# A change to a kernel

A Trainium2 kernel in raw Bass. Each change is traced through the code before it is run; then its result is given, and at the end why.

## The inputs

From the reference program:

~~~python
D_MODEL = 1024
BATCH = 1
SEQ = 256
DEPTH = 2
CHUNK = 64
N_BRANCH = 4
BR_WIDTH = D_MODEL // 4
POOL_WINDOWS = (2, 4, 8, 16)
POOL_GROUPS = len(POOL_WINDOWS)
POOL_GW = BR_WIDTH // POOL_GROUPS
DIFF_HEADS = 4
DIFF_QK_DIM = BR_WIDTH // (2 * DIFF_HEADS)
DIFF_V_DIM = 2 * DIFF_QK_DIM
ROPE_THETA = 10000.0
Q_BLOCK = 128
CONV_WIDTH = 31
SGU_LEN = 128
SGU_GROUPS = 4
SGU_GW = BR_WIDTH // SGU_GROUPS
D_FF = 2816
N_EXPERTS = 8
TOP_K = 2
D_FF_EXPERT = 3584
N_DENSE = (DEPTH + 1) // 2
N_MOE = DEPTH // 2
EPS = 1e-6
NEG_INF = -1e30
IN_A = BR_WIDTH
IN_Q = DIFF_HEADS * 2 * DIFF_QK_DIM
IN_K = DIFF_HEADS * 2 * DIFF_QK_DIM
IN_V = DIFF_HEADS * DIFF_V_DIM
IN_C = 2 * BR_WIDTH
IN_D = 2 * BR_WIDTH
D_IN = IN_A + IN_Q + IN_K + IN_V + IN_C + IN_D
kernel_name = "hybrid_gated_pool_diffattn_conv_sgu_moe"
~~~

The reference program's inputs, by name, type and shape:

~~~text
x: float32 [1, 256, 1024]
norm1_g: float32 [2, 1024]
w_in: float32 [2, 1024, 2048]
w_gate: float32 [2, 1024, 4096]
b_gate: float32 [2, 4096]
w_branch: float32 [2, 4, 256, 1024]
w_out: float32 [2, 1024, 1024]
pool_w: float32 [2, 4, 64, 64]
pool_scale: float32 [2, 256]
attn_qn_g: float32 [2, 32]
attn_kn_g: float32 [2, 32]
lam_q1: float32 [2, 32]
lam_k1: float32 [2, 32]
lam_q2: float32 [2, 32]
lam_k2: float32 [2, 32]
attn_subln_g: float32 [2, 64]
conv_w: float32 [2, 31, 256]
conv_b: float32 [2, 256]
conv_ln_g: float32 [2, 256]
conv_ln_b: float32 [2, 256]
sgu_ln_g: float32 [2, 256]
sgu_ln_b: float32 [2, 256]
sgu_w: float32 [2, 4, 128, 128]
sgu_b: float32 [2, 4, 128]
norm2_g: float32 [2, 1024]
ffn_w1: float32 [1, 1024, 2816]
ffn_w3: float32 [1, 1024, 2816]
ffn_w2: float32 [1, 2816, 1024]
moe_router: float32 [1, 1024, 8]
moe_w1: float32 [1, 8, 1024, 3584]
moe_w3: float32 [1, 8, 1024, 3584]
moe_w2: float32 [1, 8, 3584, 1024]
~~~

## The kernel

This version passes the check below. Parts that the changes do not touch are left out, as marked.

~~~python
import math
from contextlib import ExitStack
import numpy as np
import concourse.bass as bass
from concourse import mybir
F32 = mybir.dt.float32
F32R = mybir.dt.float32r
I32 = mybir.dt.int32
ALU = mybir.AluOpType
ACT = mybir.ActivationFunctionType
AX = mybir.AxisListType.X
P = 128
D = 1024
T = 256
TT = T // P
KT = D // P
L = 2
# ... lines 18 to 33 left out
HI = 3
LO = 3
LO_AHEAD = 2
CAP = 128
MU = 512
S_MOE = FE // MU
# ... lines 40 to 43 left out
HEAD = 2
LEAD = 2
FEW = 64
# ... lines 47 to 61 left out
C_ID, C_TRI, C_COS, C_SIN, C_INV, C_IOTA = 0, 128, 256, 288, 320, 832
# ... lines 63 to 67 left out
def shape_constants():
# ... lines 69 to 81 left out
    for t in range(TT):
        c[:, C_TOK + t] = np.arange(P * t, P * t + P)
    by_count = list(SMALL) + [p for p in range(1, E) if p not in SMALL] + [0]
    c[:, C_TIE:C_TIE + E] = np.arange(E) / 16 + np.where(np.arange(E) == HEAD, 2 * T, 0)
# ... lines 86 to 91 stand in the diff
        self.units, self.index = [], {}
        self.split, self.splits = {}, []
        self.acc_units = 0
    def job(self, key, bank):
        self.jobs[key] = (bank, self.uses[bank])
        self.uses[bank] += 1
    def unit(self, key, used):
        n = len(self.units)
        self.index[key] = n
# ... lines 101 to 107 left out
def make_plan():
# ... lines 109 to 124 left out
    for l in range(L):
# ... lines 126 to 145 left out
        p.job(("var", l), 3)
        for i in BR_ORDER:
            for q in range(4):
                p.job(("br", l, i, q), 4 + q)
            p.unit(("branch", l, i), ("ready", ("br", l, i, 3)))
        for b in range(4):
            p.job(("y", ("out", l), b), b)
        for u in range(4):
            p.unit(("out", l, u), ("ready", ("y", ("out", l), 3)) if u == 3 else p.acc())
# ... lines 155 to 160 stand in the diff
    p.job("logits", 0)
    p.job("places", 1)
    p.job("most", 6)
    return p
# ... lines 165 to 170 left out
SEQ = step_order()
# ... lines 172 to 184 left out
        self.first = {key: 2 * n for n, key in enumerate(self.loads)}
        self.halves = 2 * len(self.loads)
        self.whole = {self.first[("h1", i, 0)] + WHOLE_Q for i in range(STEPS) if is_few(i) and SEQ[i][1] in WHOLE_STEPS}
        self.split = [m for m in range(self.halves) if m not in self.whole]
# ... lines 189 to 191 left out
def trunk_kernel(nc, x, norm1_g, w_in, w_gate, b_gate, w_branch, w_out, pool_w, pool_scale,
# ... lines 193 to 195 left out
    plan = make_plan()
    ex = Experts()
    lam_init = [0.8 - 0.6 * math.exp(-0.3 * l) for l in range(L)]
    with ExitStack() as ctx:
        def sb(name, shape, dt=F32):
            return ctx.enter_context(nc.sbuf_tensor(name, shape, dt))
        def sem(name):
            return ctx.enter_context(nc.semaphore(name))
        bank = [ctx.enter_context(nc.psum_tensor(f"bank{b}", [P, 512], F32)) for b in range(8)]
        ring = sb("ring", [P, SLOTS, 2048])
        x_tok = sb("x_tok", [P, TT, D])
        shared8k = sb("shared8k", [P, 2048])
        xn = shared8k[:, :].rearrange("p (t d) -> p t d", t=TT)
# ... lines 209 to 232 left out
        rms = sb("rms", [P, TT])
        rstd = sb("rstd", [P, TT])
# ... lines 235 to 240 left out
        ident = const[:, C_ID:C_ID + P]
# ... lines 242 to 281 left out
        crms = sb("crms", [P, T])
# ... lines 283 to 300 left out
        sil = qk_raw[:, :, :, :].rearrange("p t i c -> p t (i c)")
# ... lines 302 to 316 left out
        ones = sb("ones", [P, P])
# ... lines 318 to 385 left out
        ready = [sem(f"bank{b}_ready") for b in range(8)]
        drained = [sem(f"bank{b}_drained") for b in range(8)]
# ... lines 388 to 400 left out
        ones_set = sem("ones_set")
        eps_set = sem("eps_set")
        bd_zero = sem("bd_zero")
        ws_lower = sem("ws_lower")
        x_part = sem("x_part")
        rms_ready = sem("rms_ready")
# ... lines 407 to 412 stand in the diff
        all_lo = sem("all_lo")
        act_ready = sem("act_ready")
        y_hi_ready = sem("y_hi_ready")
        y_ready = sem("y_ready")
        m_hi_ready = sem("m_hi_ready")
# ... lines 418 to 423 stand in the diff
        rot_ready = sem("rot_ready")
        z_shifted = sem("z_shifted")
        z_rooted = sem("z_rooted")
# ... lines 427 to 460 left out
        def wait_free(pe, key):
            b, n = plan.jobs[key]
            if n > 0:
                pe.wait_ge(drained[b], n)
        def wait_ready(eng, key):
            b, n = plan.jobs[key]
            eng.wait_ge(ready[b], n + 1)
        def wait_drained(eng, key):
            b, n = plan.jobs[key]
            eng.wait_ge(drained[b], n + 1)
        def bank_of(key):
            return bank[plan.jobs[key][0]]
        def signals(ins, sems, key):
            ins.then_inc(sems[plan.jobs[key][0]], 1)
# ... lines 475 to 483 left out
        def wait_hi(eng, m):
            eng.wait_ge(hi_ready[m % HI], m // HI + 1)
        def wait_lo(eng, m):
            eng.wait_ge(lo_ready[m % LO], m // LO + 1)
        def split_hi(m):
            raw = wait_raw(nc.scalar, plan.splits[m])
# ... lines 490 to 542 left out
        def drams(key):
# ... lines 544 to 556 left out
            _, which, s = key
# ... lines 558 to 560 left out
        def expert_drams(key, expert):
            kind, i, j = key
            e, s = SEQ[i]
            at = bass.ds(expert(e), 1)
# ... lines 565 to 570 left out
        def _(sp):
            def wait_freed(n):
                if n in plan.split:
                    wait_lo(sp, plan.split[n])
                else:
                    wait_used(sp, n)
            for t in range(TT):
                sp.dma_start(x_tok[:, t, :], x[0, P * t:P * t + P, :]).then_inc(x_loaded[t], 16)
            units = len(plan.units)
            for n in range(units):
                if n >= SLOTS:
                    wait_freed(n - SLOTS)
                if n == 0:
                    sp.dma_start(ring[:, 0, EARLY], drams(plan.units[0][0])[:, EARLY]).then_inc(first_loaded, 16)
                    sp.dma_start(ring[:, 0, LATE], drams(plan.units[0][0])[:, LATE]).then_inc(loaded[0], 16)
                    continue
                sp.dma_start(ring[:, n % SLOTS, :], drams(plan.units[n][0])).then_inc(loaded[n % SLOTS], 16)
                if n == 2:
                    sp.dma_start(const[:, P:C_N], table[:, P:C_N]).then_inc(const_loaded, 16)
                    sp.dma_start(par_rows[PC_CW:PC, :, :], conv_w.rearrange("l t (h p) -> (t h) l p", p=P)).then_inc(rows_loaded, 16)
                    for c0, c, rows in ((PC_BG, 32, b_gate), (PC_PS, 2, pool_scale), (PC_CB, 2, conv_b), (PC_CG, 2, conv_ln_g),
                                        (PC_CBB, 2, conv_ln_b)):
                        sp.dma_start(par_rows[c0:c0 + c, :, :], rows.rearrange("l (k p) -> k l p", p=P)).then_inc(rows_loaded, 16)
            sp.wait_ge(merged_ready, 4 * L)
            sp.dma_start(g_row, norm2_g[L - 1, :].partition_broadcast(P)).then_inc(g_row_loaded, 16)
            values = {0: HEAD}
            def expert(e):
                if e not in values:
                    sp.wait_ge(perm_ready, 1)
                    values[e] = sp.value_load(perm_i[0:1, e:e + 1], min_val=0, max_val=E - 1)
                return values[e]
            for n, key in enumerate(ex.loads):
                j = n % RAW
                if n == RAW:
# ... lines 605 to 611 stand in the diff
                    for m in (2 * (n - RAW), 2 * (n - RAW) + 1):
                        if m in ex.whole:
                            sp.wait_ge(half_used, m + 1)
                        else:
                            wait_half_lo(sp, m)
                elif j >= MORE:
                    wait_freed(max(u for u in range(units) if u % SLOTS == j - MORE))
                sp.dma_start(raw_of(n), expert_drams(key, expert)).then_inc(raw_loaded[j], 16)
            sp.wait_ge(x_stored, 16 * TT)
        @block.gpsimd
        def _(pool):
            pool.memset(ident, 1.0).then_inc(ident_ones, 1)
            pool.wait_ge(ident_ones, 1)
            for sign in (1, -1):
                ins = pool.affine_select(out=ident, in_=ident, compare_op=ALU.is_ge, fill=0.0, base=0, pattern=[[-sign, P]],
                                         channel_multiplier=sign)
                if sign == 1:
                    ins.then_inc(ident_ones, 1)
                    pool.wait_ge(ident_ones, 2)
                else:
                    ins.then_inc(ident_set, 1)
# ... lines 633 to 636 left out
            pool.memset(ones[:, :], 1.0).then_inc(ones_set, 1)
# ... lines 638 to 667 left out
            for e in range(E):
# ... lines 669 to 678 left out
                pool.indirect_dma_start(out[0], bass.IndirectOffsetOnAxis(ap=slot_token[slots, e:e + 1], axis=0),
                                        y_slot[e % 2][slots, :], None, compute_op=ALU.add).then_inc(scattered, 16)
            pool.wait_ge(scattered, 16 * E)
        @block.tensor
        def _(pe):
            def transposes(key, pairs):
                wait_free(pe, key)
                for o, i in pairs:
                    n = i.shape[0]
                    last = pe.transpose(o, i, ident[0:n, 0:n])
                signals(last, ready, key)
            def norm_transposes(l, which):
# ... lines 691 to 697 stand in the diff
                            last = pe.transpose(bank_of((which, l, j))[:, T * (k % 2) + P * t:T * (k % 2) + P * t + P],
# ... lines 699 to 715 stand in the diff
                signals(last, ready, key)
            def tok_unit(key, ukey, k_guard=None):
                if plan.index[ukey] == 0:
                    w, wl = (part[:, 0, :].rearrange("p (k c) -> p k c", k=KT) for part in (w_hi, w_lo))
                else:
                    w, wl = parts(pe, ukey, "p (k c) -> p k c", KT)
                wait_free(pe, key)
                for t in range(TT):
                    for k in range(KT):
                        if plan.index[ukey] == 0 and t == 0 and k == 0:
# ... lines 726 to 738 stand in the diff
                else:
                    w, wl = parts(pe, ukey, "p (k d) -> p k d", 2)
                for t in range(TT):
                    for n in range(2):
                        b = 2 * t + n
# ... lines 744 to 749 stand in the diff
                                last = pe.matmul(bank[b][:, :], lhs(k, t), w[:, k, cols], start=start, stop=stop)
                            else:
                                last = three(bank[b][:, :], lhs(k, t), (w[:, k, cols], wl[:, k, cols]), start, stop)
                        if final:
                            signals(last, ready, ("y", ykey, b))
                if not final:
                    last.then_inc(acc_unit_used, 1)
            def ffn(key, steps, k_guard=None):
                for s in range(steps + 1):
# ... lines 759 to 764 stand in the diff
                                 lambda k, t: tuple(a[:, (s - 1) % 2, T * k + P * t:T * k + P * t + P] for a in (act_hi, act_lo)),
                                 s == 1, s == steps)
            def scores(l, qb):
                for b in range(4):
# ... lines 769 to 870 left out
            for l in range(L):
# ... lines 872 to 892 left out
                pe.wait_ge(merged_ready, 4 * l + 1)
                acc_unit(("out", l, 0), ("out", l), lambda k, t: merged[:, k, P * t:P * t + P], True, False)
                for u in range(1, 4):
# ... lines 896 to 904 stand in the diff
                pe.wait_ge(x_part, 4 * (2 * L - 2) + j + 1)
                transposes(("xT", j), [(bank_of(("xT", j))[:, P * k:P * k + P], x_tok[:, t, 512 * h + P * k:512 * h + P * k + P])
                                       for k in range(4)])
            wait_free(pe, "logits")
            pe.wait_ge(router_scaled, 1)
            for t in range(TT):
                for k in range(KT):
# ... lines 912 to 918 left out
            pe.wait_ge(ones_set, 1)
# ... lines 920 to 963 left out
            def outer_few(i, amid=None):
                first, final = SEQ[i][1] == 0, SEQ[i][1] == S_MOE - 1
# ... lines 966 to 1017 left out
            def tell_slots(e):
                pe.wait_ge(pick_ready, e + 1)
                at = slice(2, 4) if e == 1 else slice(0, 2)
# ... lines 1021 to 1047 left out
            def gathered_experts():
                for i in range(STEPS + 1):
# ... lines 1050 to 1058 left out
                            inner_few("h1", i, tile, 4, e if s == 0 else None)
                        else:
                            inner("h1", i, [(tile, 4)], ex.rank.get, e if s == 0 else None)
# ... lines 1062 to 1071 left out
                            inner_few("h3", i, tile, 6)
                        else:
                            inner("h3", i, [(tile, 6)], ex.rank.get)
# ... lines 1075 to 1087 left out
                    if i >= 1:
# ... lines 1089 to 1092 left out
                        amid = None
                        if i == STEPS - 1:
                            def amid():
                                turn_hidden(STEPS - 1)
                        elif coming is not None:
                            def amid():
                                pe.wait_ge(hg_ready, 2 * coming + 1)
                                bring(coming, 1)
# ... lines 1101 to 1108 left out
            def all_tokens():
# ... lines 1110 to 1116 left out
                for i in range(STEPS + 1):
# ... lines 1118 to 1126 left out
                    if i < STEPS:
                        inner("h1", i, [(tiles[t], 4 + t) for t in range(TT)], int)
                        inner("h3", i, [(tiles[t], 6 + t) for t in range(TT)], int)
                    if i >= 1:
                        if i >= 2:
# ... lines 1132 to 1138 stand in the diff
            pe.wait_ge(fold_set, 1)
            pe.wait_ge(eye_set, 1)
            most_tokens = pe.value_load(most_i[0:1, 0:1])
            with pe.If(most_tokens < CAP + 1):
# ... lines 1143 to 1146 left out
        def _(act_e):
            steps = [0]
            def step(ins):
                steps[0] += 1
                ins.then_inc(act_step, 1)
                act_e.wait_ge(act_step, steps[0])
            fn = act_e.activation
            done = [0]
            def hi_until(m):
                while done[0] <= min(m, n_split - 1):
                    split_hi(done[0])
                    done[0] += 1
            def after(key):
                hi_until(plan.split[plan.index[key]] + HI)
            for c0, src in ((0, norm1_g), (KT, norm2_g)):
                act_e.dma_start(gain_rows[c0:c0 + KT, :, :], src.rearrange("l (k p) -> k l p", p=P)).then_inc(gains_loaded, 16)
            def copy_out(key, dst, func=ACT.Identity, **kw):
                wait_ready(act_e, key)
                signals(fn(dst, bank_of(key)[:, 0:dst.free_size()] if len(dst.shape) == 2 else
                           bank_of(key)[:, 0:dst.shape[1] * dst.shape[2]].rearrange("p (a b) -> p a b", a=dst.shape[1]),
                           func, **kw), drained, key)
            def norm(l, which):
                n = 2 * l + (which == "n2")
                first = {0: ("in", 0, "q"), 1: ("h1", "dense", 0), 2: ("in", 1, "q"), 3: None}[n]
# ... lines 1171 to 1177 stand in the diff
                    if n == 0:
                        act_e.wait_ge(x_loaded[t], 16)
                        step(fn(squares, x_tok[:, t, :], ACT.Square, accum_out=ssq[:, t, 0:1]))
                        fn(rms[:, t:t + 1], ssq[:, t, 0:1], ACT.Sqrt, scale=1.0 / D, bias=eps[:, :]).then_inc(rms_ready, 1)
                        continue
                    for h in range(2):
                        act_e.wait_ge(x_part, 4 * (n - 1) + 2 * t + h + 1)
                        step(fn(squares[:, 512 * h:512 * h + 512], x_tok[:, t, 512 * h:512 * h + 512], ACT.Square,
# ... lines 1186 to 1191 stand in the diff
                            copy_out(("xT", 2), xT[:, 1, 0:512], ACT.Copy)
                    fn(rms[:, t:t + 1], ssq[:, t, 1:2], ACT.Sqrt, scale=1.0 / D, bias=rms0[:, t:t + 1]).then_inc(rms_ready, 1)
                if n == 0:
                    split_first_hi()
                    done[0] = 1
# ... lines 1197 to 1213 stand in the diff
                        wait_ready(act_e, ("s", l, 0, b))
                        signals(fn(sc0[:, b::4, :], bank[b][:, :].rearrange("p (c k) -> p c k", c=CT)[:, :, 0:P], ACT.Identity),
                                drained, ("s", l, 0, b))
                if g == 1:
                    wait_ready(act_e, ("pool", l))
                    for c in range(CT):
                        last = fn(yT[0][:, c, :], bank_of(("pool", l))[:, T * c:T * c + T], ACT.Copy,
                                  scale=par[:, l, PC_PS + c:PC_PS + c + 1])
                    signals(last, drained, ("pool", l))
# ... lines 1223 to 1236 left out
                if g == 9:
                    wait_ready(act_e, ("o", l))
                    fn(osq[:, :, :], bank_of(("o", l))[:, :].rearrange("p (m d) -> p m d", m=MAPS), ACT.Square).then_inc(o_squared, 1)
# ... lines 1240 to 1246 left out
                if g == 13:
                    copy_out(("ybT", l), yT[1][:, :, :])
                    wait_ready(act_e, ("var", l))
                    signals(fn(crms[:, :], bank_of(("var", l))[:, 0:T], ACT.Sqrt, bias=eps[:, :]), drained, ("var", l))
            def ffn(key, nsteps):
                hi_until(plan.split[plan.index[("h1", key, 0)]] + HI - 1)
                for s in range(nsteps + 1):
                    for w in ("h1", "h3", "w2"):
                        ukey = (w, key, s - (w == "w2"))
# ... lines 1256 to 1265 stand in the diff
                        else:
                            after(ukey)
            def y_hi(l, n):
                i = BR_ORDER[n]
# ... lines 1270 to 1280 left out
            def m_hi(l, u):
# ... lines 1282 to 1284 left out
                else:
                    wait_used(act_e, plan.index[("out", l, 1)])
                fn(act_hi[:, (u + 1) % 2, :], merged_of(u), ACT.Copy).then_inc(m_hi_ready, 1)
            act_e.wait_ge(eps_set, 1)
            for l in range(L):
                norm(l, "n1")
                for w in IN_ORDER:
# ... lines 1292 to 1310 left out
                    elif w == "dv":
# ... lines 1312 to 1314 left out
                        signals(last, drained, key)
# ... lines 1316 to 1465 left out
        def _(dve):
            steps = [0]
            tt, ts, stt = dve.tensor_tensor, dve.tensor_scalar, dve.scalar_tensor_tensor
            def step(ins):
                steps[0] += 1
                ins.then_inc(dve_step, 1)
                dve.wait_ge(dve_step, steps[0])
            lows = [0]
            def lo_until(m):
                while lows[0] <= min(m, n_split - 1):
                    split_lo(lows[0])
                    lows[0] += 1
            def at(key):
                return plan.split[plan.index[key]]
            FIRST = {0: ("in", 0, "q"), 1: ("h1", "dense", 0), 2: ("in", 1, "q")}
            def norm(l, which):
                n = 2 * l + (which == "n2")
                if n == 3:
                    for t in range(TT):
                        key = ("xT", 2 * t + 1)
# ... lines 1486 to 1491 stand in the diff
                        dve.wait_ge(g_row_loaded, 16)
                    for h in range(2):
                        cols = slice(512 * h, 512 * h + 512)
                        if n == 3:
                            stt(out=xn[:, t, cols], in0=x_tok[:, t, cols], scalar=rstd[:, t:t + 1], in1=g_row[:, cols],
                                op0=ALU.mult, op1=ALU.mult).then_inc(xn_ready, 1)
                        else:
                            ts(xn[:, t, cols], x_tok[:, t, cols], rstd[:, t:t + 1], None, ALU.mult).then_inc(xn_ready, 1)
                if n == 0:
                    wait_ready(dve, "gains")
                    signals(dve.tensor_copy(gains[:, :, :, :].rearrange("p l i k -> p (l i k)"), bank_of("gains")[:, 0:L * 2 * KT]),
                            drained, "gains")
                    wait_drained(dve, "gains")
                    split_first_lo()
                    lows[0] = 1
                if n == 3:
                    return
                for j in range(4):
                    if n == 0 and j == 2:
                        split_rest_lo()
                    dve.wait_ge(h_hi_ready, 4 * n + j + 1)
                    for k in (2 * j, 2 * j + 1):
# ... lines 1514 to 1529 stand in the diff
                dve.wait_ge(qk_squared, l + 1)
                dve.tensor_reduce(qk_ss[:, :], qk_sq[:, :, :], AX, ALU.add).then_inc(qk_summed, 1)
            def rope_scale(l):
                dve.wait_ge(qk_rooted, l + 1)
                step(dve.reciprocal(qk_rstd[:, :], qk_rms[:, :]))
                flat = "p t i (m d) -> p (t i m) d"
                step(tt(qk_raw[:, :, :, :].rearrange(flat, d=QK), qk_raw[:, :, :, :].rearrange(flat, d=QK),
                        qk_rstd[:, :].unsqueeze(2).to_broadcast([P, TT * 2 * MAPS, QK]), ALU.mult))
# ... lines 1538 to 1541 left out
            def rope_turn(l, part):
# ... lines 1543 to 1551 left out
                else:
                    tt(ra[:, :, :, :], v[:, :, :, hi], c, ALU.mult)
                    step(tt(rb[:, :, :, :], v[:, :, :, lo], s, ALU.mult))
                    tt(r[:, :, :, hi], ra[:, :, :, :], rb[:, :, :, :], ALU.add).then_inc(rot_ready, 1)
# ... lines 1556 to 1578 left out
            def z_norm_scale(l):
# ... lines 1580 to 1585 left out
                tt(zv[:, :, :], zv[:, :, :], slb[:, l, :].unsqueeze(1).to_broadcast([P, TT, BR]), ALU.add).then_inc(z_normed, 1)
            def row_max(l, qb):
# ... lines 1588 to 1593 left out
                ts(nmax[:, qb, :], smax[:, qb, :], -SCALE, None, ALU.mult).then_inc(nmax_ready, 1)
            taps = [0, 0]
            def conv(l, n):
                if taps[0] != l:
                    taps[:] = [l, 0]
                for i in range(taps[1], min(taps[1] + n, TAPS * CT)):
                    k, c = divmod(i, CT)
                    col = PC_CW + 2 * k + c
                    if k == 0:
                        ins = ts(cy[:, c, :], u_pad[:, c, 0:T], par[:, l, col:col + 1],
                                 par[:, l, PC_CB + c:PC_CB + c + 1], ALU.mult, ALU.add)
                    else:
                        dve.wait_ge(dve_step, tap_done[c])
                        ins = stt(out=cy[:, c, :], in0=u_pad[:, c, k:k + T], scalar=par[:, l, col:col + 1],
                                  in1=cy[:, c, :], op0=ALU.mult, op1=ALU.add)
                    if i == TAPS * CT - 1:
                        ins.then_inc(conv_ready, 1)
                    else:
                        steps[0] += 1
                        tap_done[c] = steps[0]
                        ins.then_inc(dve_step, 1)
# ... lines 1615 to 1628 left out
            def gate_positions(l):
# ... lines 1630 to 1634 left out
                signals(tt(yT[3][:, :, :], yT[3][:, :, :], zu[:, :, :], ALU.mult), drained, ("sv", l))
            def conv_shift(l):
# ... lines 1637 to 1641 left out
                dve.sem_inc(drained[plan.jobs[("mean", l)][0]], 1)
            def conv_scale(l):
                wait_drained(dve, ("var", l))
                step(dve.reciprocal(crms[:, :], crms[:, :]))
                tt(cy[:, :, :], cy[:, :, :], crms[:, :].unsqueeze(1).to_broadcast([P, CT, T]), ALU.mult).then_inc(c_normed, 1)
# ... lines 1647 to 1653 left out
            def o_sums(l):
                dve.wait_ge(o_squared, l + 1)
                dve.tensor_reduce(oss[:, :], osq[:, :, :], AX, ALU.add).then_inc(o_summed, 1)
            def o_norm(l):
# ... lines 1658 to 1660 left out
                signals(tt(o_n[:, :, :], bank_of(("o", l))[:, :].rearrange("p (m d) -> p m d", m=MAPS),
                           orstd[:, :].unsqueeze(2).to_broadcast([P, MAPS, VD]), ALU.mult), drained, ("o", l))
                wait_drained(dve, ("o", l))
                tt(o_n[:, :, :], o_n[:, :, :], subg[:, l, :].unsqueeze(1).to_broadcast([P, MAPS, VD]), ALU.mult)\
                    .then_inc(o_normed, 1)
            def ffn(key, nsteps):
                for s in range(nsteps + 1):
                    for w in ("h1", "h3", "w2"):
                        ukey = (w, key, s - (w == "w2"))
# ... lines 1670 to 1678 stand in the diff
                        g = sil[:, s % 2, :]
                        signals(tt(g, bank_of(ukey)[:, :], g, ALU.mult), drained, ukey)
                        wait_drained(dve, ukey)
                        dve.tensor_copy(act_hi[:, s % 2, :], g).then_inc(act_hi_dve, 1)
                        dve.wait_ge(act_hi_dve, s + 1)
                        tt(act_lo[:, s % 2, :], g, act_hi[:, s % 2, :].bitcast(F32), ALU.subtract).then_inc(act_ready, 1)
            dve.memset(eps[:, :], EPS).then_inc(eps_set, 1)
            for l in range(L):
                norm(l, "n1")
# ... lines 1688 to 1703 left out
                signals(tt(u_pad[:, :, PAD:PAD + T], bank_of(("ca", l))[:, :].rearrange("p (c t) -> p c t", c=CT), sig[:, :, :], ALU.mult),
                        drained, ("ca", l))
# ... lines 1706 to 1757 left out
                for n, i in enumerate(BR_ORDER):
# ... lines 1759 to 1761 left out
                    for q in range(4):
# ... lines 1763 to 1766 left out
                        if n == 0:
                            signals(tt(m, bank_of(key)[:, :], gt, ALU.mult), drained, key)
                        else:
                            signals(tt(prod[:, q % 2, :], bank_of(key)[:, :], gt, ALU.mult), drained, key)
                            wait_drained(dve, key)
                            ins = tt(m, m, prod[:, q % 2, :], ALU.add)
                            if n == 3:
                                ins.then_inc(merged_ready, 1)
# ... lines 1775 to 1781 left out
                else:
# ... lines 1783 to 1785 left out
                    tt(fold[:, :], ident[:, 0:FEW], ident[:, FEW:P], ALU.add).then_inc(fold_set, 1)
                    dve.memset(eye_r[:, FEW:P].bitcast(F32), 0.0)
                    dve.tensor_copy(eye_r[:, 0:FEW], ident[:, FEW:P]).then_inc(eye_set, 1)
                    for padded in (chosen_p, place_p, gate_p):
                        dve.memset(padded[:, :, :], 0.0)
                    dve.tensor_copy(of_token[:, :, :, 1], token.unsqueeze(2).to_broadcast([P, TT, E]))
# ... lines 1792 to 1795 left out
                        last = dve.memset(rank[:, :, e:e + 1], float(E - e))
                    step(last)
                add_y(("out", l))
# ... lines 1799 to 1805 stand in the diff
            def first_max(src, top, hot):
                step(dve.tensor_reduce(top[:, :], src[:, :, :], AX, ALU.max))
                step(tt(eq[:, :, :], src[:, :, :], wide(top[:, :]), ALU.is_equal))
# ... lines 1809 to 1813 left out
            step(stt(out=lg2[:, :, :].rearrange("p t e -> p (t e)"), in0=hot1[:, :, :].rearrange("p t e -> p (t e)"), scalar=-3e38,
                     in1=lg.rearrange("p t e -> p (t e)"), op0=ALU.mult, op1=ALU.add))
            first_max(lg2, top2, hot2)
            tt(chosen[:, :, now], hot1[:, :, :], hot2[:, :, :], ALU.add).then_inc(chosen_ready, 1)
            step(tt(diff[:, :], top2[:, :], top1[:, :], ALU.subtract))
            tt(diff[:, :], diff[:, :], rstd[:, :], ALU.mult).then_inc(diff_ready, 1)
# ... lines 1820 to 1822 left out
            def choose(e):
# ... lines 1824 to 1826 left out
                at = place[:, :, HEAD + 1:HEAD + 2] if e == 0 else place_p[:, :, e + 1:e + 2]
# ... lines 1828 to 1853 left out
            def weights():
                dve.wait_ge(ed_ready, 1)
                ts(den[:, :], ed[:, :], 1.0, None, ALU.add).then_inc(weight_step, 1)
                dve.wait_ge(weight_step, 1)
                dve.reciprocal(wt1[:, :], den[:, :]).then_inc(weight_step, 1)
# ... lines 1859 to 1864 left out
                tt(gate[:, :, now], hot1[:, :, :], hot2[:, :, :], ALU.add).then_inc(gate_ready, 1)
# ... lines 1866 to 1894 left out
            def gathered_lo(e, c, b):
# ... lines 1896 to 1898 left out
                if e in SMALL:
                    ins = tt(h_hi[:, ks, t0 + FEW:t0 + CAP], src[:, :, 0:FEW], h_hi[:, ks, t0:t0 + FEW].bitcast(F32), ALU.subtract)
                else:
                    ins = tt(h_lo[:, ks, t0:t0 + CAP], src, h_hi[:, ks, t0:t0 + CAP].bitcast(F32), ALU.subtract)
                ins.then_inc(hg_ready, 1)
            def copy_slots(e):
                dve.wait_ge(of_slot_ready, e + 1)
                at = 2 if e == 1 else 0
# ... lines 1907 to 1969 left out
            def all_tokens():
# ... lines 1971 to 1984 left out
                for u in range(ex.halves):
# ... lines 1986 to 1993 left out
                    if done == ("w2", 1, 1):
                        e = SEQ[i][0]
                        dve.wait_ge(half_used, u + 1)
                        for q in range(4):
                            t, n = divmod(q, 2)
                            xs = x_tok[:, t, 512 * n:512 * n + 512]
                            if i >= 1:
                                dve.wait_ge(x_added, 4 * (i - 1) + q + 1)
                                ins = stt(out=xs, in0=bank[q][:, :], scalar=gate_p[:, t, e + 1:e + 2], in1=xs, op0=ALU.mult, op1=ALU.add)
                            else:
                                dve.wait_ge(x_stored, 16 * TT)
                                ins = ts(xs, bank[q][:, :], gate_p[:, t, e + 1:e + 2], None, ALU.mult)
                            ins.then_inc(x_added, 1)
                    turn = 0 if (i == 0 and done == ("h3", 1, 1)) else i + 1 if done == ("w2", 1, 1) else STEPS
                    if turn < STEPS:
                        dve.wait_ge(acth_done, turn + 1)
                        for t in range(TT):
                            at = (slice(None), slice(None), slice(P * t, P * t + P))
# ... lines 2012 to 2056 left out
~~~

## The check

Each version is built for the chip and then run in the instruction-level simulator with its race detector on. The run must end, and the outputs must be finite and agree with the reference within bounds. A version can fail by a data race, a semaphore race, a deadlock, NaN or inf, wrong values, a read of memory that it has not written, or a refusal by the build. The simulator fills memory that was never written with NaN and refuses most reads of bytes that still belong to an earlier tile.

## Change 1, to the kernel above

~~~diff
--- before.py
+++ after.py
@@ -86,6 +86,7 @@
     for r, p in enumerate(by_count):
         c[:, C_WANT + p] = r
     return c
+NORMS = [("n1", 0), ("n2", 0), ("n1", 1)]
 class Plan:
     def __init__(self):
         self.jobs, self.uses = {}, [0] * 8
@@ -155,6 +156,7 @@
         if l == 0:
             for j in range(4):
                 p.job(("n2", l, j), 4 + j)
+            p.job("rstd_row", 0)
             ffn("dense", S_DENSE)
     for j in range(4):
         p.job(("xT", j), 4 + j)
@@ -407,6 +409,7 @@
         hi_ready = [sem(f"w_hi{i}_ready") for i in range(HI)]
         lo_ready = [sem(f"w_lo{i}_ready") for i in range(LO)]
         h_hi_ready = sem("h_hi_ready")
+        h_lo_ready = sem("h_lo_ready")
         router_scaled = sem("router_scaled")
         all_turned = sem("all_turned")
         all_hi = sem("all_hi")
@@ -418,6 +421,8 @@
         m_ready = sem("m_ready")
         act_hi_dve = sem("act_hi_dve")
         xn_ready = sem("xn_ready")
+        rstd_spread = sem("rstd_spread")
+        silu_done = sem("silu_done")
         qk_squared = sem("qk_squared")
         qk_summed = sem("qk_summed")
         qk_rooted = sem("qk_rooted")
@@ -605,7 +610,7 @@
                     sp.wait_ge(x_part, 4 * (2 * L - 1))
                     for t in range(TT):
                         sp.dma_start(out[0, P * t:P * t + P, :], x_tok[:, t, :]).then_inc(x_stored, 16)
-                    sp.wait_ge(xn_ready, 2 * TT * 2 * L)
+                    sp.wait_ge(xn_ready, 2 * TT * (2 * L - 1))
                     for t in range(TT):
                         sp.dma_start(xn_rows[P * t:P * t + P, :], xn[:, t, :]).then_inc(xn_stored, 16)
                 if n >= RAW:
@@ -691,7 +696,7 @@
                 for t in range(TT):
                     for j in range(4):
                         if j % 2 == 0:
-                            pe.wait_ge(xn_ready, 2 * TT * (2 * l + (which == "n2")) + 2 * t + j // 2 + 1)
+                            pe.wait_ge(xn_ready, 2 * TT * l + 2 * t + j // 2 + 1)
                         if t == 0:
                             wait_free(pe, (which, l, j))
                         for k in (2 * j, 2 * j + 1):
@@ -699,17 +704,40 @@
                                                 xn[:, t, P * k:P * k + P], ident)
                         if t == TT - 1:
                             signals(last, ready, (which, l, j))
+            def raw_transposes(t):
+                for k in range(KT):
+                    key = ("n2", 0, k // 2)
+                    if k % 4 == 0:
+                        pe.wait_ge(x_part, 2 * t + k // 4 + 1)
+                    if t == 0 and k % 2 == 0:
+                        wait_free(pe, key)
+                    last = pe.transpose(bank_of(key)[:, T * (k % 2) + P * t:T * (k % 2) + P * t + P],
+                                        x_tok[:, t, P * k:P * k + P], ident)
+                    if t == TT - 1 and k % 2 == 1:
+                        signals(last, ready, key)
+            def spread_rstd():
+                pe.wait_ge(ones_set, 1)
+                pe.wait_ge(rstd_spread, 1)
+                wait_free(pe, "rstd_row")
+                for t in range(TT):
+                    last = pe.matmul(bank_of("rstd_row")[:, P * t:P * t + P], ones[:, :], xn[:, t, 0:P], start=True, stop=True)
+                signals(last, ready, "rstd_row")
             def three(out_, a, b, start, stop):
                 pe.matmul(out_, a[0], b[0], start=start, stop=False)
                 pe.matmul(out_, a[0], b[1], start=False, stop=False)
                 return pe.matmul(out_, a[1], b[0], start=False, stop=stop)
+            def wait_lows(guard, k):
+                if k % 2 == 0:
+                    pe.wait_ge(h_lo_ready, 4 * NORMS.index(guard) + k // 2 + 1)
+                else:
+                    wait_drained(pe, (*guard, k // 2))
             def feat_unit(key, ukey, k_guard=None):
                 w, wl = parts(pe, ukey, "p (k c) -> p k c", KT)
                 wait_free(pe, key)
                 for c in range(2):
                     for k in range(KT):
-                        if k_guard and c == 0 and k % 2 == 0:
-                            wait_drained(pe, (*k_guard, k // 2))
+                        if k_guard and c == 0:
+                            wait_lows(k_guard, k)
                         cols = slice(P * c, P * c + P)
                         last = three(bank_of(key)[:, T * c:T * c + T], (w[:, k, cols], wl[:, k, cols]),
                                      (h_hi[:, k, :], h_lo[:, k, :]), k == 0, k == KT - 1)
@@ -726,13 +754,13 @@
                             pe.wait_ge(first_lo, 1)
                         if plan.index[ukey] == 0 and t == 0 and k == KT // 2:
                             wait_lo(pe, 0)
-                        if k_guard and t == 0 and k % 2 == 0:
-                            wait_drained(pe, (*k_guard, k // 2))
+                        if k_guard and t == 0:
+                            wait_lows(k_guard, k)
                         toks = slice(P * t, P * t + P)
                         last = three(bank_of(key)[:, T * t:T * t + US], (h_hi[:, k, toks], h_lo[:, k, toks]),
                                      (w[:, k, :], wl[:, k, :]), k == 0, k == KT - 1)
                 signals(last, ready, key)
-            def acc_unit(ukey, ykey, lhs, first, final):
+            def acc_unit(ukey, ykey, lhs, first, final, amid=None):
                 whole = ukey[0] == "out" and ukey[2] == 0
                 if whole:
                     w = wait_raw(pe, plan.index[ukey]).rearrange("p (k d) -> p k d", k=2)
@@ -744,6 +772,8 @@
                         cols = slice(512 * n, 512 * n + 512)
                         if first:
                             wait_free(pe, ("y", ykey, b))
+                        if amid and b == 3:
+                            amid()
                         for k in range(2):
                             start, stop = first and k == 0, final and k == 1
                             if whole:
@@ -759,6 +789,8 @@
                     if s < steps:
                         feat_unit(("h1", key, s), ("h1", key, s), k_guard if s == 0 else None)
                         feat_unit(("h3", key, s), ("h3", key, s), None)
+                    if s == 0:
+                        spread_rstd()
                     if s >= 1:
                         pe.wait_ge(act_ready, s)
                         acc_unit(("w2", key, s - 1), key,
@@ -896,9 +928,9 @@
                     pe.wait_ge(m_ready, 3 * l + u)
                     acc_unit(("out", l, u), ("out", l),
                              lambda k, t: tuple(a[:, (u + 1) % 2, T * k + P * t:T * k + P * t + P] for a in (act_hi, act_lo)),
-                             False, u == 3)
+                             False, u == 3, (lambda: raw_transposes(0)) if l == 0 and u == 3 else None)
                 if l == 0:
-                    norm_transposes(l, "n2")
+                    raw_transposes(1)
                     ffn("dense", S_DENSE, k_guard=("n2", 0))
             for j in range(4):
                 t, h = divmod(j, 2)
@@ -1132,7 +1164,7 @@
                             pe.wait_ge(x_added, 4 * (i - 1))
                         outer(i - 1, lambda c: [(act4_hi[:, c, toks], act4_lo[:, c, toks], 2 * t) for t, toks in enumerate(tiles)], int,
                               True, True)
-            pe.wait_ge(xn_ready, 2 * TT * 2 * L)
+            pe.wait_ge(xn_ready, 2 * TT * (2 * L - 1))
             for c in range(2):
                 gather(0, c, 5 + 2 * c)
             pe.wait_ge(most_ready, 1)
@@ -1171,7 +1203,7 @@
                 m = n_split if first is None else plan.split[plan.index[first]]
                 squares = sil[:, :, :].rearrange("p a b -> p (a b)")
                 if n > 0:
-                    hi_until(m)
+                    hi_until(m + (n == 1))
                 if n != 2:
                     step(fn(rms0[:, 0:1], eps[:, :], ACT.Sqrt))
                 for t in range(TT):
@@ -1186,6 +1218,8 @@
                                 accum_out=ssq[:, t, h:h + 1]))
                         if h == 0:
                             step(fn(rms0[:, t:t + 1], ssq[:, t, 0:1], ACT.Identity, scale=1.0 / D, bias=eps[:, :]))
+                        if n == 1 and t == 1 and h == 0:
+                            gained(l, which)
                         if n == 3 and t == 1 and h == 0:
                             wait_lo(act_e, plan.split[max(u for u in range(len(plan.units)) if u % SLOTS == SLOTS - 1)])
                             copy_out(("xT", 0), xT[:, 0, 0:512], ACT.Copy)
@@ -1197,17 +1231,22 @@
                     wait_drained(act_e, "gains")
                 else:
                     hi_until(m + 1)
-                if n == 3:
-                    return
+                if n != 1 and n != 3:
+                    gained(l, which)
+                if n != 3:
+                    norm_end(n)
+            def gained(l, which):
                 for j in range(4):
-                    if n == 0 and j == 2:
+                    if (l, which) == (0, "n1") and j == 2:
                         split_rest_hi()
                     wait_ready(act_e, (which, l, j))
                     for k in (2 * j, 2 * j + 1):
                         last = fn(h_hi[:, k, :], bank_of((which, l, j))[:, T * (k % 2):T * (k % 2) + T], ACT.Copy,
                                   scale=gains[:, l, int(which == "n2"), k:k + 1])
                     last.then_inc(h_hi_ready, 1)
-                hi_until(m + HI - 1)
+            def norm_end(n):
+                first = {0: ("in", 0, "q"), 1: ("h1", "dense", 0), 2: ("in", 1, "q")}[n]
+                hi_until(plan.split[plan.index[first]] + HI - 1)
             def hooks(l, g):
                 if g == 0:
                     for b in range(4):
@@ -1256,10 +1295,8 @@
                         if ukey not in plan.index:
                             continue
                         if w == "h1":
-                            wait_ready(act_e, ukey)
-                            if s >= 2:
-                                act_e.wait_ge(act_ready, s - 1)
-                            signals(fn(sil[:, s % 2, :], bank_of(ukey)[:, :], ACT.Silu), drained, ukey)
+                            wait_drained(act_e, ukey)
+                            fn(sil[:, s % 2, :], sil[:, s % 2, :], ACT.Silu).then_inc(silu_done, 1)
                         if w == "w2" and s == nsteps:
                             step(fn(rms0[:, 0:1], eps[:, :], ACT.Sqrt))
                             hi_until(plan.split[plan.index[ukey]] + 1)
@@ -1486,6 +1523,8 @@
                         wait_ready(dve, key)
                         signals(dve.tensor_copy(xT[:, t, 512:1024], bank_of(key)[:, :]), drained, key)
                 for t in range(TT):
+                    if n == 1:
+                        break
                     dve.wait_ge(rms_ready, TT * n + t + 1)
                     step(dve.reciprocal(rstd[:, t:t + 1], rms[:, t:t + 1]))
                     if n == 3:
@@ -1514,16 +1553,28 @@
                         src = bank_of((which, l, j))[:, T * (k % 2):T * (k % 2) + T]
                         last = stt(out=h_lo[:, k, :], in0=src, scalar=gains[:, l, int(which == "n2"), k:k + 1],
                                    in1=h_hi[:, k, :].bitcast(F32), op0=ALU.mult, op1=ALU.subtract)
-                    signals(last, drained, (which, l, j))
-                if n < 3:
-                    lo_until(at(FIRST[n]) + 1)
-            def add_y(key):
+                        if k % 2 == 0:
+                            last.then_inc(h_lo_ready, 1)
+                        else:
+                            signals(last, drained, (which, l, j))
+                lo_until(at(FIRST[n]) + 1)
+                if n == 1:
+                    dve.wait_ge(rms_ready, TT * n + TT)
+                    step(dve.reciprocal(rstd[:, :], rms[:, :]))
+                    for t in range(TT):
+                        last = ts(xn[:, t, 0:P], ident, rstd[:, t:t + 1], None, ALU.mult)
+                    last.then_inc(rstd_spread, 1)
+            def add_y(key, scaled=False):
                 for t in range(TT):
                     for n in range(2):
                         k = ("y", key, 2 * t + n)
                         xs = x_tok[:, t, 512 * n:512 * n + 512]
                         wait_ready(dve, k)
-                        tt(xs, bank_of(k)[:, :], xs, ALU.add).then_inc(drained[2 * t + n], 1)
+                        if scaled:
+                            ins = stt(out=xs, in0=bank_of(k)[:, :], scalar=rstd[:, t:t + 1], in1=xs, op0=ALU.mult, op1=ALU.add)
+                        else:
+                            ins = tt(xs, bank_of(k)[:, :], xs, ALU.add)
+                        ins.then_inc(drained[2 * t + n], 1)
                         wait_drained(dve, k)
                         dve.sem_inc(x_part, 1)
             def rope_sums(l):
@@ -1670,9 +1721,19 @@
                         if ukey not in plan.index:
                             continue
                         lo_until(at(ukey) + (1 if s == nsteps else LO_AHEAD))
-                        if w != "h3":
+                        if w == "w2":
                             continue
-                        wait_drained(dve, ("h1", key, s))
+                        if w == "h1":
+                            if s == 0:
+                                wait_ready(dve, "rstd_row")
+                                signals(dve.tensor_copy(crms[:, :], bank_of("rstd_row")[:, 0:T]), drained, "rstd_row")
+                                wait_drained(dve, "rstd_row")
+                            wait_ready(dve, ukey)
+                            signals(tt(sil[:, s % 2, :].rearrange("p (c t) -> p c t", c=2),
+                                       bank_of(ukey)[:, :].rearrange("p (c t) -> p c t", c=2),
+                                       crms[:, :].unsqueeze(1).to_broadcast([P, 2, T]), ALU.mult), drained, ukey)
+                            continue
+                        dve.wait_ge(silu_done, s + 1)
                         wait_ready(dve, ukey)
                         if s >= 2:
                             dve.wait_ge(acc_unit_used, acc_at(key, s - 2))
@@ -1799,7 +1860,7 @@
                 norm(l, "n2")
                 if l == 0:
                     ffn("dense", S_DENSE)
-                    add_y("dense")
+                    add_y("dense", scaled=True)
             now = slice(1, E + 1)
             def wide(col):
                 return col.unsqueeze(2).to_broadcast([P, TT, E])
~~~

### Trace

1. Hunks in order.
- `NORMS` lists three (which, l) pairs. The plan gains job `"rstd_row"` on bank 0 before `ffn("dense")`.
- New semaphores: `h_lo_ready`, `rstd_spread`, `silu_done`.
- The `xn_ready` totals drop from 16 to 12 (SP, PE), and the transposes' base becomes `2 * TT * l`.
- PE gains `raw_transposes` (x_tok to banks 4-7), `spread_rstd` (ones × xn to bank 0), `wait_lows`, and `amid` in `acc_unit`.
- ACT: `hi_until(m + 1)` early for n=1, `gained` called inside the t loop, `norm_end`, and Silu in place on `sil`.
- DVE: no xn scaling for n=1, `h_lo_ready` on even k, diag(rstd) into xn[:, t, 0:128], `add_y(scaled)`, and crms holding the rstd row that scales h1 into `sil`.

2. Is the algebra kept? The dense FFN now sees x·g instead of x·rstd·g. DVE multiplies h1 by crms before Silu, so that factor is exact. h3 stays unscaled. `w2` is linear in the product for each token, so y needs one rstd factor, and `stt(out=xs, in0=bank_of(k), scalar=rstd[:, t:t + 1], in1=xs, mult, add)` gives y·rstd + x. Is rstd still n=1's value then? Its next printed write is in `norm(1, "n1")`, later on DVE. The values agree up to rounding.

3. The row: `ts(xn[:, t, 0:P], ident, rstd[:, t:t+1])` is diag(rstd_t), and `ones`ᵀ times that puts rstd_t[j] in column j of every partition. Columns P*t..P*t+127 for t=0,1 give 256 tokens in order, matching `crms [P, T]`. h1's bank is T*c + t, so the `(c t)` view with crms broadcast over c fits the 512 columns of `sil`. Both matmuls set start in one bank, but neither accumulates further, so clearing bits costs nothing. Operands are legal: SBUF into PE, one PSUM input on DVE.

4. `xn_ready`: n=0 gives 4, n=1 gives 0, n=2 gives 4, n=3 gives 4, which is 12 = 2·2·3. For l=1, `norm_transposes` waits 4 + 2t + j//2 + 1: first 5, last 8. SP and gather wait for 12. `norm_transposes` is now needed only for "n1". These counts agree.

5. `raw_transposes(0)` sits at b==3 of ("out",0,3). Does PE wait on something it must itself supply? It waits x_part ≥ 1 and ≥ 2. These come from `add_y` for banks 0 and 1, whose ready signals were attached at b=0 and b=1, already issued. `raw_transposes(1)` waits 3 and 4, after bank 3 has signalled. DVE needs nothing later from PE for those. The DVE lines just before `add_y(("out", l))` are partly left out; the printed lookahead would reach at most out3 + 2 = m+1, whose LO slot needs out2, already used.

6. Banks 4-7: `wait_free(n2, j)` at t=0 requires the branch job drained. Ready is signalled only at t=1, odd k, after all four pieces, so no reader meets a PE write. Bank 3's open group is in another bank and keeps its bits. PE reads x_tok[:,0] while DVE writes x_tok[:,1]; those bytes are disjoint. The next write of x_tok[:,0] follows a dense y signal issued later in PE order.

7. ACT n=1: `hi_until(m + 1)`. Splits run out1=m-3, out2=m-2, out3=m-1, h1=m, h3=m+1. With HI=3, m+1 needs out2 used, not out3. PE finishes out2 before the `amid` stall, and the `m_hi` work for out3 must precede `norm`, since the loop itself waits on out3's sums. No cycle.

8. `gained` at t=1, h=0 waits on n2 banks 0..3, hence x_part 4, which needs only PE and DVE. It increments `h_hi_ready` to 5..8, matching DVE's 4·1+j+1. Then h=1 proceeds and the final `rms_ready` is 4, exactly DVE's `TT * n + TT`. For n=0 and n=2 the call stays after the loop, and n=3 is skipped.

9. `wait_lows`: even k waits h_lo_ready 4·index + k//2 + 1. For ("n2",0) that is 5,6,7,8, and DVE adds four per norm for n=0,1,2. Odd k waits drained (n2,0,j). Each h_lo follows DVE's wait on the pair's h_hi, so h_hi is covered too.

10. Could PE and DVE deadlock around `spread_rstd`? PE issues h1 0 and h3 0 first. Their weights m and m+1 have lo from `lo_until(at(FIRST[n]) + 1)`, and `rstd_spread` comes after that. DVE then reaches h1, s=0, and needs lo m+2. LO slot m-1 is out3, used, and hi m+2 comes from `norm_end`. Then it waits on rstd_row, which PE issues after h3 0. The h1/h3 bank list is left out, but y dense accumulates in 0-3, so they lie in 4-7. A shared bank at s=0 is not shown. y dense bank 0 waits for rstd_row's drain, done at s=0.

11. FFN trips. s=0: DVE writes sil and drains h1; ACT waits that, runs Silu, then `after` gives hi m+3. DVE's h3 needs lo m+3 and `silu_done` 1. s=1: h1 needs hi m+4, from ACT's h3 `after` at s=0; h3 needs m+5, from `after(h1 1)`, following DVE's own drain. w2 0 needs m+6, from h3 1. s=2: h1 needs m+7, from `after(w2 0)`; PE uses w2 0 after act_ready 1. The last trip only adds 1. Every wait is on earlier work.

12. ACT's dropped `act_ready` wait: who protects sil slot 0 at s=2? DVE now writes it. Its own s=0 reads came before s=1's waits on `drained` and `act_hi_dve`, signalled by later DVE instructions; the Trainium skill gives VectorE a strict FIFO queue. ACT's s=0 Silu was awaited through `silu_done` 1. For s=0, ACT's squares in the same bytes finish under `step` before `rms_ready` 4, which DVE waited on.

13. xn and crms lifetimes: xn is written after `rms_ready` 4, later than the old writes, and PE's read ends before rstd_row is ready. Other aliases of `shared8k` are left out. crms was last used by layer 0's conv; layer 1's Sqrt follows PE work that depends on n=2's xn_ready. RAW on crms is closed by `wait_drained(dve, "rstd_row")`, and on rstd by `step`. PE waits `ones_set`.

14. Weighing: no fault is found in the printed lines. The riskiest access is DVE's new write of `sil`, which ACT filled with squares; `dve.wait_ge(rms_ready, TT * n + TT)` closes it at the start and `silu_done` closes it per step. Remaining doubt lies in left-out lines, such as the h1/h3 banks. The forecast is a pass.

Verdict before the run: it passes the check (chance of passing: 87 in 100).

### Result

The version passed the check. It also gave the right result on a Trainium2 chip.

## Why change 1 passed

A near version failed with a data race:

~~~text
PsumBankConflict: PSUM bank conflict (core 0): DVE READ(bank4) and the earlier Activation READ(bank4) both use PSUM bank 4, partitions 0-31, and nothing orders them: the earlier instruction is Activation instruction #10 and engine DVE is only synchronized with Activation instructions through #9.
Prior Instruction I-22012 : ACT Activation out=[dt.float32r@h_hi_set+256:[[2048, 128], [1, 256]]] in=[dt.float32@bank4_set+256:[[512, 128], [1, 256]], 0, dt.float32@gains_set+1:[[32, 128], [1, 1]], 0] func=ActivationFunctionType.Copy  update:S[h_hi_ready]++1
[cut]
~~~

From that version to this one:

~~~diff
--- before.py
+++ after.py
@@ -1244,5 +1244,5 @@
                         last = fn(h_hi[:, k, :], bank_of((which, l, j))[:, T * (k % 2):T * (k % 2) + T], ACT.Copy,
                                   scale=gains[:, l, int(which == "n2"), k:k + 1])
-                        last.then_inc(h_hi_ready, 1)
+                    last.then_inc(h_hi_ready, 1)
             def norm_end(n):
                 first = {0: ("in", 0, "q"), 1: ("h1", "dense", 0), 2: ("in", 1, "q")}[n]
@@ -1549,6 +1549,6 @@
                     if n == 0 and j == 2:
                         split_rest_lo()
+                    dve.wait_ge(h_hi_ready, 4 * n + j + 1)
                     for k in (2 * j, 2 * j + 1):
-                        dve.wait_ge(h_hi_ready, KT * n + k + 1)
                         src = bank_of((which, l, j))[:, T * (k % 2):T * (k % 2) + T]
                         last = stt(out=h_lo[:, k, :], in0=src, scalar=gains[:, l, int(which == "n2"), k:k + 1],
~~~

The place most easily broken is the hand-off of each gained transpose bank from ACT to DVE. Two values of k share one bank, at `T * (k % 2)`, and both engines read it: ACT for `h_hi`, DVE for `h_lo`.

Here `last.then_inc(h_hi_ready, 1)` stands after ACT's inner k loop, and `dve.wait_ge(h_hi_ready, 4 * n + j + 1)` before DVE's. Both ACT reads of a bank therefore finish before DVE's first.

The near version counted per k, with `dve.wait_ge(h_hi_ready, KT * n + k + 1)`. The named ACT instruction writes `h_hi_set+256` from `bank4_set+256` with `gains_set+1`: k=1 of layer 0's n1. DVE was ordered only through ACT #9, likely k=0, so its bank 4 read, likely the k=0 `stt`, could overlap ACT #10. The DVE instruction is cut from the message.

The rule is in the message and in the Trainium skill's PSUM page: ACT and DVE reads of one bank and quadrant collide, even at disjoint columns. Splitting DVE's output signal per k is safe, because `h_lo_ready` only releases PE reads of SBUF; the bank is still released by the odd-k `drained`. The kernel before the change had the same pair wait.

The trace in hindsight. The trace closed the deciding hand-off only for data: step 8 matched the counts 5..8 and step 9 noted DVE's wait on "the pair's h_hi". It never asked whether ACT and DVE could read one bank at once, and step 14 named `sil` as the riskiest access instead.

Step 8 is false in "waits on n2 banks 0..3": those jobs are j = 0..3 on banks 4 to 7, from `p.job(("n2", l, j), 4 + j)`.

Steps 5 and 7 rest partly on left-out split lines, and step 10 guesses the h1/h3 banks. The pass settles these orders for the checker's run, and the chip run gave the right result. The recounted semaphore values and the lookahead up to m+7 hold.

To carry over. When a hand-off between ACT and DVE is made finer, check whether two of the new pieces share a PSUM bank and quadrant: if they do, the wait must cover every read by the first engine of that bank and quadrant that nothing orders after the second engine's read, not only the columns the second engine reads.
